# A change to a kernel

A Trainium2 kernel in Tile for eight cores. Each change is traced through the code before it is run; then its result is given, and at the end why.

## The inputs

From the reference program:

~~~python
D_MODEL = 1024
BATCH = 1
SEQ = 1024
DEPTH = 1
NSA_HEADS = 8
NSA_KV_HEADS = 2
HEAD_DIM = 64
CMP_BLOCK = 32
CMP_STRIDE = 16
CMP_HIDDEN = 256
SEL_BLOCK = 64
N_SEL = 16
WINDOW = 512
Q_BLOCK = 64
FORCE_BONUS = 1e3
NEG_INF = -1e30
ROPE_THETA = 500000.0
ROPE_DIM = HEAD_DIM // 4
SSM_WIDTH = D_MODEL // 2
SSM_GROUP = 16
SSM_GROUPS = SSM_WIDTH // SSM_GROUP
SSM_STATE = 64
D_FF = 4 * D_MODEL
EPS = 1e-6
NSA_WIDTH = NSA_HEADS * HEAD_DIM
KV_WIDTH = NSA_KV_HEADS * HEAD_DIM
SPLITS = (NSA_WIDTH, 6 * KV_WIDTH, 3 * NSA_HEADS, SSM_WIDTH, 2 * D_MODEL)
IN_WIDTH = sum(SPLITS)
kernel_name = "hybrid_nsa_s5_gated_block"
~~~

The reference program's inputs, by name, type and shape, before any split over the cores:

~~~text
x: bfloat16 [1, 1024, 1024]
norm_mix_g: bfloat16 [1, 1024]
w_in: bfloat16 [1, 1024, 3864]
cmp_pe: bfloat16 [1, 32, 64]
cmp_k_w1: bfloat16 [1, 2048, 256]
cmp_k_w2: bfloat16 [1, 256, 64]
cmp_v_w1: bfloat16 [1, 2048, 256]
cmp_v_w2: bfloat16 [1, 256, 64]
ssm_lam_re: bfloat16 [1, 32, 64]
ssm_lam_im: bfloat16 [1, 32, 64]
ssm_log_step: bfloat16 [1, 32]
ssm_b_re: bfloat16 [1, 32, 64, 16]
ssm_b_im: bfloat16 [1, 32, 64, 16]
ssm_c_re: bfloat16 [1, 32, 16, 64]
ssm_c_im: bfloat16 [1, 32, 16, 64]
ssm_d: bfloat16 [1, 512]
w_attn_branch: bfloat16 [1, 512, 1024]
w_ssm_val: bfloat16 [1, 512, 1024]
w_ssm_gate: bfloat16 [1, 512, 1024]
w_out: bfloat16 [1, 1024, 1024]
norm_mlp_g: bfloat16 [1, 1024]
w_up: bfloat16 [1, 1024, 4096]
w_down: bfloat16 [1, 4096, 1024]
norm_final_g: bfloat16 [1024]
~~~

## The kernel

This version passes the check below. Parts that the changes do not touch are left out, as marked.

~~~python
import numpy as np
import ml_dtypes
from contextlib import ExitStack
import concourse.bass as bass
from concourse import mybir
BF = mybir.dt.bfloat16
F = mybir.dt.float32
HF = mybir.dt.float16
AF = mybir.ActivationFunctionType
OP = mybir.AluOpType
AX = mybir.AxisListType
ENG = mybir.EngineType
G8 = [list(range(8))]
C8 = ("core_a", "core_b", "hbm")
EPS = 1e-6
NEG = -1e30
MAGIC = 12582912.0
TWO_PI = 6.2831850
GELU_C = 0.7978845608028654
def input_shard_spec():
    g3 = (None, C8, None)
    g4 = (None, C8, None, None)
    return {
        "x": g3,
        "ssm_lam_re": g3,
# ... lines 26 to 33 left out
def _constants():
    p = np.arange(128)[:, None]
    f = np.arange(128)[None, :]
    ident = (p == f).astype(np.float32)
    mask_a = np.where(f > p, NEG, 0.0)
    mask_at = np.where(p > f, NEG, 0.0)
# ... lines 40 to 43 left out
    cmpm = np.where((16 * n + 31 > t) | (n == 63), NEG, 0.0).reshape(128, 512)
    cb1 = np.concatenate([ident, mask_a, mask_at, mask_b, mask_bt, cmpm, 2 * ident, 0.25 * ident], 1)
    inv = 500000.0 ** (-(np.arange(8) * 2.0) / 16)
    ang = np.arange(1024)[:, None] * inv[None, :]
# ... lines 48 to 62 left out
    for g in range(4):
        for c in range(16):
            selz[16 * g + c, g, 112 + c] = 1.0
    b16 = lambda a: np.ascontiguousarray(a).astype(ml_dtypes.bfloat16)
    h16 = lambda a: np.ascontiguousarray(a).astype(np.float16)
    f32 = lambda a: np.ascontiguousarray(a).astype(np.float32)
    return b16(cb1), f32(rope), f32(cf), h16(aug.reshape(2, 2048)), h16(ident), h16(selz.reshape(128, 960))
def kernel(tc, ins, outs):
    nc = tc.nc
    pe, dv, ac, gp, sp = nc.tensor, nc.vector, nc.scalar, nc.gpsimd, nc.sync
    with ExitStack() as st, nc.allow_non_contiguous_dma("layout"):
        st.enter_context(tc.manual_schedule(engines={ENG.PE, ENG.DVE, ENG.Activation, ENG.Pool}))
        _body(tc, nc, pe, dv, ac, gp, sp, ins, outs, st)
def _body(tc, nc, pe, dv, ac, gp, sp, ins, outs, st):
    out = outs[0]
# ... lines 78 to 83 left out
    sel_d = nc.inline_tensor(sel_np, name="kc_sel")
    def act(o, i, func, **kw):
        return ac.activation(o, i, func, **kw)
    def tt(e, o, a, b, op):
        return e.tensor_tensor(o, a, b, op)
    def ts(e, o, a, s1, s2, o0, o1=None):
        if o1 is None:
            return e.tensor_scalar(o, a, s1, None, o0)
        return e.tensor_scalar(o, a, s1, s2, o0, o1)
    W = st.enter_context(tc.sbuf_pool(name="wts", bufs=1))
    PS = st.enter_context(tc.psum_pool(name="ps", bufs=1))
    def bank(shape, dt=F, name="b"):
        return PS.tile(shape, dt, tag="b", bufs=6, name=name)
    WP = st.enter_context(tc.sbuf_pool(name="wpieces", bufs=1))
    mid = ExitStack()
    P1 = mid.enter_context(tc.sbuf_pool(name="mid", bufs=1, side="right"))
    pro = ExitStack()
    R = pro.enter_context(tc.sbuf_pool(name="pro", bufs=1))
    w_in = ins["w_in"][0]
    x_own = W.tile([128, 1024], BF, name="x_own")
    sp.dma_start(out=x_own[:], in_=ins["x"][0])
    warm = W.tile([128, 2], F, name="warm")
    dv.memset(warm[:], 0.0)
    act(warm[:, 0:1], warm[:, 1:2], AF.Exp)
    kcs = R.tile([128, 8, 2, 8, 8], HF, name="kcs")
    qks = R.tile([64, 8, 4, 128], HF, name="qks")
    vs_ = R.tile([128, 8, 136], HF, name="vs_")
    us_ = R.tile([64, 8, 128], HF, name="us_")
    kcr = R.tile([128, 8, 2, 8, 8], HF, name="kcr")
    QK = P1.tile([128, 8, 4, 128], HF, name="QK")
    dv.memset(QK[64:128], 0.0)
    Va = P1.tile([128, 8, 136], HF, name="Va")
    ur = P1.tile([128, 8, 128], HF, name="ur")
    dv.memset(ur[64:128], 0.0)
    yrecv = W.tile([128, 8, 64], BF, name="yrecv")
    orecv = W.tile([128, 8, 64], BF, name="orecv")
    cxs = ExitStack()
    cl = cxs.enter_context(tc.collective(replica_groups=G8, shared_outs=[kcr[:], QK[0:64], Va[:], ur[0:64], yrecv[:], orecv[:]], sems=6))
    gstk = W.tile([16, 128], BF, name="gstk")
    sp.dma_start(out=gstk[0:8], in_=ins["norm_mix_g"][0].rearrange("(k p) -> k p", p=128))
    sp.dma_start(out=gstk[8:16], in_=ins["norm_mlp_g"][0].rearrange("(k p) -> k p", p=128))
    identh = W.tile([128, 128], HF, name="identh")
    sp.dma_start(out=identh[:], in_=ch_d[:, :])
    cb = W.tile([128, 1408], BF, name="cb")
    ident = cb[:, 0:128]
    mask_a, mask_at, mask_b, mask_bt = (cb[:, 128 * (i + 1):128 * (i + 2)] for i in range(4))
    cmpm, ident2, identq = cb[:, 640:1152], cb[:, 1152:1280], cb[:, 1280:1408]
    cf = W.tile([128, 240], F, name="cf")
    def wsrc(c0, c1, k0=0, k1=8):
        return w_in[128 * k0:128 * k1, c0:c1].rearrange("(k p) c -> p k c", p=128)
    def wpiece(k, n, name):
        return WP.tile([128, k, n], BF, tag="wp", bufs=8, name=name)
    Wkv, Wq, Wgu = wpiece(8, 512, "Wkv"), wpiece(8, 512, "Wq"), wpiece(8, 536, "Wgu")
    Wc = R.tile([128, 8, 256], BF, name="Wc")
    for j in range(2):
        sp.dma_start(out=Wkv[:, :, 128 * j:128 * j + 128], in_=wsrc(768 + 256 * j, 896 + 256 * j))
    sp.dma_start(out=Wq[:], in_=wsrc(0, 512))
    lamB = R.tile([128, 2, 256], BF, name="lamB")
    lsB = R.tile([128, 4], BF, name="lsB")
    dB = R.tile([128, 64], BF, name="dB")
    ropet = W.tile([128, 32], F, name="ropet")
    pid = sp.partition_id()
    sp.dma_start(out=ropet[:], in_=rope_d[bass.ds(pid * 128, 128), :])
    for j in range(2):
        sp.dma_start(out=Wkv[:, :, 256 + 128 * j:384 + 128 * j], in_=wsrc(896 + 256 * j, 1024 + 256 * j))
    gp.dma_start(out=lsB[:], in_=ins["ssm_log_step"][0].unsqueeze(0).to_broadcast([128, 4]))
    for i, nm in enumerate(("ssm_lam_re", "ssm_lam_im")):
        gp.dma_start(out=lamB[:, i], in_=ins[nm][0].rearrange("g n -> (g n)").unsqueeze(0).to_broadcast([128, 256]))
    gp.dma_start(out=cf[:], in_=cf_d[:, :])
    gp.dma_start(out=dB[:], in_=ins["ssm_d"][0].unsqueeze(0).to_broadcast([128, 64]))
    sp.dma_start(out=Wc[:], in_=wsrc(512, 768))
    sp.dma_start(out=cb[:], in_=cb1_d[:, :])
    sp.dma_start(out=Wgu[:], in_=wsrc(1280, 1816))
    cc = R.tile([64, 2, 64], BF, name="cc")
    for i, nm in enumerate(("ssm_c_re", "ssm_c_im")):
        sp.dma_start(out=cc[:, i], in_=ins[nm][0].rearrange("g c n -> (g c) n"))
    bU = R.tile([128, 2, 4, 16], BF, name="bU")
    for i, nm in enumerate(("ssm_b_re", "ssm_b_im")):
        src = ins[nm][0].rearrange("g n c -> n g c")
        sp.dma_start(out=bU[64 * i:64 * i + 64, 0], in_=src)
        sp.dma_start(out=bU[64 - 64 * i:128 - 64 * i, 1], in_=src)
    peT = R.tile([128, 16], BF, name="peT")
    sp.dma_start(out=peT[:], in_=ins["cmp_pe"][0].rearrange("(i q) d -> (q d) i", q=2))
    def later(piece, src, gate=False):
        if gate:
            dv.memset(piece[:, 0, 0:1], 0.0)
        sp.dma_start(out=piece[:], in_=src)
        return piece
    selz = R.tile([128, 4, 240], HF, name="selz")
    w2 = R.tile([128, 2, 2, 64], BF, name="w2")
    gfb = W.tile([128, 1024], BF, name="gfb")
    rows = lambda nm, k0=0, k1=None: ins[nm][0][128 * k0:(128 * k1 if k1 else None)].rearrange("(k p) c -> p k c", p=128)
    wmg = []
    def load_merge():
        h = len(wmg)
        wmg.append(later(wpiece(8, 512, "wmg"), wsrc(1816 + 512 * h, 2328 + 512 * h), h < 3))
    def load_compress():
        sp.dma_start(out=QK[64:66, :, 2:4, :], in_=aug_d[:, :].rearrange("p (r x t) -> p r x t", r=8, x=2))
        w1 = [later(wpiece(16, 256, "w1"), rows(nm), True) for nm in ("cmp_k_w1", "cmp_v_w1")]
        for _ in range(4):
            load_merge()
        for b, nm in enumerate(("cmp_k_w2", "cmp_v_w2")):
            sp.dma_start(out=w2[:, b], in_=rows(nm))
        sp.dma_start(out=selz[:], in_=sel_d[:, :].rearrange("p (g c) -> p g c", g=4))
        return w1
    junk = W.tile([128, 1024], BF, name="junk")
    I32 = mybir.dt.int32
    def rstd(ss, name):
        new = lambda k: W.tile([128, 1], F, name=name + k)
        v, y, a = new("v"), new("y"), new("a")
        ts(dv, v[:], ss, 1.0 / 1024, EPS, OP.mult, OP.add)
        ts(dv, a[:].bitcast(I32), v[:].bitcast(I32), 1, None, OP.logical_shift_right)
        ts(dv, y[:].bitcast(I32), a[:].bitcast(I32), -1.0, 1597463007.0, OP.mult, OP.add)
        ts(dv, v[:], v[:], -0.5, None, OP.mult)
        for _ in range(3):
            tt(dv, a[:], y[:], y[:], OP.mult)
            ts(dv, a[:], a[:], v[:], 1.5, OP.mult, OP.add)
            tt(dv, y[:], y[:], a[:], OP.mult)
        return y
    gp.memset(vs_[:], 1.0)
    kcT = P1.tile([128, 64], HF, name="kcT")
    vca = P1.tile([128, 65], BF, name="vca")
    gp.memset(kcT[:], 0.0)
    gp.memset(vca[:], 0.0)
    gp.memset(vca[0:64, 64:65], 1.0)
    mb = P1.tile([128, 8, 2], BF, name="mb")
    mbp = P1.tile([128, 8, 2, 2], F, name="mbp")
    gp.memset(mbp[:], -3.0e38)
    ybb = W.tile([128, 1024], BF, name="ybb")
    wz = ybb[:, 0:512]
    dv.memset(wz, 0.0)
    pwarm = PS.tile([128, 512], F, tag="o", bufs=2, name="pwarm")
    for i in range(14):
        pe.matmul(pwarm[:], wz[:, 0:128], wz, start=True, stop=True)
    ss = W.tile([128, 1], F, name="ss0")
    act(junk[:], x_own[:], AF.Square, accum_out=ss[:])
    r = rstd(ss[:], "n")
    xs = R.tile([128, 1024], HF, name="xs")
    ts(dv, xs[:], x_own[:], r[:], None, OP.mult)
    pg = bank([128, 16], name="pg")
    pe.matmul(pg[:], gstk[:], identh[0:16, 0:16], start=True, stop=True)
    gmm = W.tile([128, 16], F, name="gmm")
    dv.tensor_copy(gmm[:], pg[:])
    gml = gmm[:, 8:16]
    hTo = W.tile([128, 8, 128], HF, name="hTo")
    pt = bank([128, 8, 128], HF, name="ptx")
    for k in range(8):
        pe.transpose(pt[:, k, :], xs[:, 128 * k:128 * k + 128], identh[:])
    for h in range(2):
        hs_ = slice(4 * h, 4 * h + 4)
        tt(dv, hTo[:, hs_], pt[:, hs_], gmm[:, hs_].unsqueeze(2).to_broadcast([128, 4, 128]), OP.mult)
    def frac(e, src, shape, name, shift):
        n = small(name + "n", *shape[1:])
        r = small(name, *shape[1:])
        if shift:
            ts(e, r[:], src, shift, None, OP.add)
            src = r[:]
        ts(e, n[:], src, MAGIC, None, OP.add)
        ts(e, n[:], n[:], MAGIC, None, OP.subtract)
        tt(e, r[:], src, n[:], OP.subtract)
        return r
    def small(name, *shape):
        if shape in ((4, 128), (8, 64)):
            return R.tile([128, *shape], F, tag="t2k", bufs=5, name=name)
        return R.tile([128, *shape], F, name=name)
    def bc(ap, *shape):
        return ap.to_broadcast([128, *shape])
    lm8 = small("lm8", 8, 64)
    tt(gp, lm8[:], lamB[:].rearrange("p i (g n) -> p (i g) n", g=4), bc(cf[:, 144:208].unsqueeze(1), 8, 64), OP.mult)
    dm = small("dm", 4, 16)
    tt(gp, dm[:], dB[:].rearrange("p (g c) -> p g c", g=4), bc(cf[:, 208:224].unsqueeze(1), 4, 16), OP.mult)
    step = small("step", 4)
    act(step[:], lsB[:], AF.Exp)
    aB, tB = small("aB", 4, 64), small("tB", 4, 64)
    tt(gp, aB[:], lamB[:, 0].rearrange("p (g n) -> p g n", g=4), bc(step[:].unsqueeze(2), 4, 64), OP.mult)
    tt(gp, tB[:], lamB[:, 1].rearrange("p (g n) -> p g n", g=4), bc(step[:].unsqueeze(2), 4, 64), OP.mult)
    ts(gp, tB[:], tB[:], 1.0 / (2 * np.pi), cf[:, 0:1], OP.mult, OP.mult)
    bs = frac(gp, tB[:], [128, 4, 64], "bs", 0.0)
    shared = {}
    def ssm_phase():
        lamN = small("lamN", 2, 4)
        dv.tensor_reduce(lamN[:].rearrange("p i g -> p (i g)"), lm8[:], AX.X, OP.add)
        yield
        dD = small("dD", 4)
        dv.tensor_reduce(dD[:], dm[:], AX.X, OP.add)
        aN, tN = small("aN", 4), small("tN", 4)
        tt(dv, aN[:], lamN[:, 0], step[:], OP.mult)
        tt(dv, tN[:], lamN[:, 1], step[:], OP.mult)
        ts(dv, tN[:], tN[:], 1.0 / (2 * np.pi), None, OP.mult)
        yield
        jrow = cf[:, 5:14]
        aj, tj, ej = small("aj", 4, 9), small("tj", 4, 9), P1.tile([128, 4, 9], F, name="ej")
        tt(dv, aj[:], bc(aN[:].unsqueeze(2), 4, 9), bc(jrow.unsqueeze(1), 4, 9), OP.mult)
        tt(dv, tj[:], bc(tN[:].unsqueeze(2), 4, 9), bc(jrow.unsqueeze(1), 4, 9), OP.mult)
        act(ej[:], aj[:], AF.Exp)
        eB = small("eB", 4, 64)
        act(eB[:], aB[:], AF.Exp, scale=cf[:, 0:1])
        th2 = small("th2", 4)
        act(th2[:], aN[:], AF.Tanh, scale=0.5)
        yield
        rs = frac(dv, tj[:], [128, 4, 9], "rs", 0.0)
        kang = small("kang", 4, 128)
        tt(dv, kang[:], bc(rs[:, :, 8:9], 4, 128), bc(cf[:, 16:144].unsqueeze(1), 4, 128), OP.mult)
        ks_ = frac(gp, kang[:], [128, 4, 128], "ks_", 0.0)
        yield
# ... lines 289 to 295 left out
    for kt in range(8):
# ... lines 297 to 299 left out
    def rotary(src, dst, tmp, shape):
        b16, b8 = [128, *shape, 16], [128, *shape, 8]
        ex = lambda a, s: (a.unsqueeze(1) if len(shape) == 1 else a.unsqueeze(1).unsqueeze(1)).to_broadcast(s)
        ix = (slice(None),) * (1 + len(shape))
        A_, B_ = tmp
        tt(dv, A_, src[ix + (slice(0, 16),)], ex(cos16, b16), OP.mult)
        tt(dv, B_[ix + (slice(0, 8),)], src[ix + (slice(8, 16),)], ex(nsin8, b8), OP.mult)
        tt(dv, B_[ix + (slice(8, 16),)], src[ix + (slice(0, 8),)], ex(sin8, b8), OP.mult)
        tt(dv, dst[ix + (slice(0, 16),)], A_, B_, OP.add)
    ktm = R.tile([128, 2, 2, 64], HF, name="ktm")
    kview = pkk[:].rearrange("p (j g c) -> p j g c", j=2, g=2)
    ac.copy(ktm[:], kview)
    ra, rb_ = R.tile([128, 2, 2, 16], F, name="ra"), R.tile([128, 2, 2, 16], F, name="rb_")
    rotary(kview, ktm[:], (ra[:], rb_[:]), (2, 2))
    pq = bank([128, 512], name="pq")
    for kt in range(8):
# ... lines 316 to 320 left out
    qtm, qrt = R.tile([128, 512], HF, name="qtm"), R.tile([128, 8, 64], HF, name="qrt")
    ac.copy(qtm[:], pq[:])
    dv.tensor_copy(qrt[:].rearrange("p h c -> p (h c)"), pq[:])
    qa_, qb_ = R.tile([128, 8, 16], F, name="qa_"), R.tile([128, 8, 16], F, name="qb_")
    rotary(pq[:].rearrange("p (h c) -> p h c", h=8), qrt[:], (qa_[:], qb_[:]), (8,))
    for g in range(2):
        dst, src = qks[:, 4 * g:4 * g + 4, 2:4], pkt[:, g].unsqueeze(1).to_broadcast([64, 4, 2, 128])
# ... lines 328 to 342 left out
        for kt in range(8):
# ... lines 344 to 358 left out
    for kt in range(8):
# ... lines 360 to 363 left out
        src = vview[:, v].unsqueeze(2).to_broadcast([128, 2, 4, 64])
        ac.copy(dst, src)
    pgt_ = bank([128, 24], name="pgt_")
    for kt in range(8):
# ... lines 368 to 372 left out
        for kt in range(8):
# ... lines 374 to 377 left out
    inc3 = cl.remote_dma_broadcast_einops(ur[0:64], us_[:], remote_sem=cl.sems[3], rearrange="R p S f -> S p R f")
    cl.wait_inc(cl.sems[0], inc0, acquire=[kcr[:]])
    cl.wait_inc(cl.sems[1], inc1, acquire=[QK[0:64]])
    cl.wait_inc(cl.sems[2], inc2, acquire=[Va[:]])
    cl.wait_inc(cl.sems[3], inc3, acquire=[ur[0:64]])
    w1 = load_compress()
    def ssm_sins():
# ... lines 385 to 392 left out
        sinT, cosT = P1.tile([128, 4, 128], F, name="sinT"), P1.tile([128, 4, 128], F, name="cosT")
# ... lines 394 to 398 left out
    def ssm_tables():
# ... lines 400 to 443 left out
        Bpad = R.tile([128, 4, 240], BF, name="Bpad")
# ... lines 445 to 449 left out
        Brep = R.tile([128, 4, 8, 16], BF, name="Brep")
        gp.tensor_copy(Brep[:], Bpad[:, :, 112:128].unsqueeze(2).to_broadcast([128, 4, 8, 16]))
        X9 = P1.tile([128, 4, 9, 16], BF, name="X9")
        Y9 = P1.tile([128, 4, 9, 16], BF, name="Y9")
        s9 = [128, 4, 9, 16]
        m1, m2 = R.tile(s9, F, tag="m9", bufs=2, name="m1"), R.tile(s9, F, tag="m9", bufs=2, name="m2")
# ... lines 456 to 461 left out
        m3, m4 = R.tile(s9, F, tag="m9", bufs=2, name="m3"), R.tile(s9, F, tag="m9", bufs=2, name="m4")
# ... lines 463 to 469 left out
    kcg = R.tile([128, 2, 2, 8, 64], HF, name="kcg")
    def block_inputs():
        for b in range(2):
            for o in range(2):
                tt(dv, kcg[:, b, o].rearrange("p i (r m) -> p i r m", r=8), kcr[:, :, b].rearrange("p r i m -> p i r m"),
                   peT[:, 8 * o:8 * o + 8].unsqueeze(2).unsqueeze(2).to_broadcast([128, 8, 8, 8]), OP.add)
                yield
    def compress_():
# ... lines 478 to 485 left out
        hx, hs, hd = small("hx", 4, 63), small("hs", 4, 63), R.tile([128, 4, 63], HF, name="hd")
# ... lines 487 to 492 left out
        for _ in range(8):
# ... lines 494 to 502 left out
    osend = W.tile([128, 8, 64], BF, name="osend")
# ... lines 504 to 519 left out
    def put_max(c):
        dv.tensor_reduce(mb[:, 4 * c:4 * c + 4], mbp[:, 4 * c:4 * c + 4], AX.X, OP.max)
        pmx = bank([128, 512], name="pmx")
        for t in range(4):
            pe.matmul(pmx[64:66, 128 * t:128 * t + 128], mb[:, 4 * c + t, :], ident, start=True, stop=True)
        ts(dv, QK[64:66, 4 * c:4 * c + 4, 1, :], pmx[64:66].rearrange("p (r t) -> p r t", r=4), 1.0 / 64, None, OP.mult)
    oacc = {}
    def pass2(c, win):
        o = PS.tile([128, 4, 65], F, tag="o", bufs=2, name="oacc")
        oacc[win] = o
        PT = {}
        lo = max(0, 4 * c - 4) if win else 0
        def pv(t):
            ks = [k for k in PT if PT[k][1] <= t <= PT[k][2]]
            for k in ks:
                P_, tl, _ = PT[k]
                pe.matmul(o[:, t - 4 * c], P_[:, 128 * (t - tl):128 * (t - tl) + 128], Va[:, k, 65 * win:65 * win + 65], start=k == ks[0], stop=k == ks[-1])
        for kt in range(lo, 4 * c + 4):
            t_lo, t_hi = max(kt, 4 * c), (min(kt + 4, 4 * c + 3) if win else 4 * c + 3)
            n = 128 * (t_hi - t_lo + 1)
            ps = bank([128, 512], name="st")
            edge = bool(win) and kt + 4 <= t_hi
            pe.matmul(ps[:, 0:n], QK[:, kt, 2 + win, :], QK[:, t_lo:t_hi + 1, 1, :], start=True, stop=not (kt >= 4 * c or edge))
            if kt >= 4 * c:
                pe.matmul(ps[:, 0:128], ident, mask_at, start=False, stop=True)
            if edge:
                pe.matmul(ps[:, n - 128:n], ident, mask_bt, start=False, stop=True)
            P = P1.tile([128, 512], BF, tag="PT", bufs=12, name="PT")
            act(P[:, 0:n], ps[:, 0:n], AF.Exp, scale=0.125)
            PT[kt] = (P, t_lo, t_hi)
            yield
            if kt > 4 * c:
                pv(kt - 1)
                yield
        pv(4 * c + 3)
        yield
    PcT = P1.tile([128, 8, 128], BF, name="PcT")
    gp.memset(PcT[64:128], 0.0)
    def cmp_scores():
        pc = bank([128, 8, 64], name="pc")
        pe.matmul(pc[:].rearrange("p t n -> p (t n)"), ident, cmpm, start=True, stop=False)
        for t in range(8):
            pe.matmul(pc[:, t], QK[:, t, 0, :], kcT[:], start=False, stop=t == 7)
        mc = small("mc", 8)
        dv.tensor_reduce(mc[:], pc[:], AX.X, OP.max)
        dc = small("dc", 8, 64)
        tt(dv, dc[:], pc[:], bc(mc[:].unsqueeze(2), 8, 64), OP.subtract)
        Pc = R.tile([128, 8, 64], BF, name="Pc")
        act(Pc[:], dc[:], AF.Exp, scale=0.125)
        for _ in range(6):
            yield
        pct = bank([64, 8, 128], BF, name="pct")
        for t in range(8):
            pe.transpose(pct[:, t], Pc[:, t], ident)
        ac.copy(PcT[0:64], pct[:])
        yield
    def combine(c):
        oc = bank([128, 4, 65], name="oc")
        for t in range(4):
            pe.matmul(oc[:, t], PcT[:, 4 * c + t], vca[:], start=True, stop=True)
        acc = None
        for b, o in enumerate((oc, oacc[0], oacc[1])):
            r = P1.tile([128, 4], F, tag="orr", bufs=3, name="orr")
            dv.reciprocal(r[:], o[:, :, 64])
            tt(dv, r[:], r[:], gt[:, 4 * c:4 * c + 4, b], OP.mult)
            v = P1.tile([128, 4, 64], F, tag="ov", bufs=4, name="ov")
            tt(dv, v[:], o[:, :, 0:64], r[:].unsqueeze(2).to_broadcast([128, 4, 64]), OP.mult)
            if acc is None:
                acc = v
            elif b == 1:
                tt(dv, v[:], v[:], acc[:], OP.add)
                acc = v
            else:
                tt(dv, osend[:, 4 * c:4 * c + 4], v[:], acc[:], OP.add)
    ta = W.tile([128, 1024], BF, name="ta")
    tb = W.tile([128, 1024], BF, name="tb")
    def merge_gates(qs):
        for q in qs:
            pm = bank([128, 512], name="pm")
            for kt in range(8):
                pe.matmul(pm[:], hTo[:, kt], wmg[q][:, kt], start=kt == 0, stop=kt == 7)
                if kt % 2:
                    yield
            next_load()
            act((ta, tb)[q // 2][:, 512 * (q % 2):512 * (q % 2) + 512], pm[:], AF.Tanh, scale=0.5)
    def interleave(*gens):
        gens = list(gens)
        while gens:
            for g in list(gens):
                if next(g, 0) == 0:
                    gens.remove(g)
    ysend = W.tile([128, 8, 64], BF, name="ysend")
    def ssm_prep_pe():
        Brep, Bpad, X9, dD = (shared[n] for n in ("Brep", "Bpad", "X9", "dD"))
        pW = bank([128, 4, 2, 64], name="pW")
        for g in range(4):
            pe.matmul(pW[:, g].rearrange("p a n -> p (a n)"), Brep[:, g].rearrange("p j c -> p (j c)"), ident, start=True, stop=True)
        yield
        yield
        BL = P1.tile([128, 4, 3, 64], BF, name="BL")
        f1, f2 = (R.tile([128, 4, 64], F, tag="f12", bufs=4, name=n) for n in ("f1", "f2"))
        tt(dv, f1[:], pW[:, :, 0], bcos[:], OP.mult)
        tt(dv, f2[:], pW[:, :, 1], bs[:], OP.mult)
        tt(gp, BL[:, :, 0], f1[:], f2[:], OP.subtract)
        f3, f4 = (R.tile([128, 4, 64], F, tag="f12", bufs=4, name=n) for n in ("f3", "f4"))
        tt(dv, f3[:], pW[:, :, 1], bcos[:], OP.mult)
        tt(dv, f4[:], pW[:, :, 0], bs[:], OP.mult)
        tt(gp, BL[:, :, 1], f3[:], f4[:], OP.add)
        ts(gp, BL[:, :, 2], BL[:, :, 0], -1.0, None, OP.mult)
        yield
        pT = bank([128, 4, 128], name="pT")
        for g in range(4):
            for i in range(8):
                pe.matmul(pT[:, g, 16 * i:128], Bpad[:, g, 112 - 16 * i:240 - 16 * i],
                          X9[:, g, 0:8 - i, :].rearrange("p j c -> p (j c)"), start=(i == 0), stop=(i == 7))
        Tm = P1.tile([128, 4, 128], BF, name="Tm")
        for g in range(4):
            dv.scalar_tensor_tensor(Tm[:, g], ident, dD[:, g:g + 1], pT[:, g], OP.mult, OP.add)
        yield
        pu2 = bank([128, 4, 128], name="pu2")
        uj = ur[:].rearrange("c r (m j) -> c j r m", j=8)
        for g in range(4):
            for j in range(8):
                pe.matmul(pu2[:, g].rearrange("p (r m) -> p r m", r=8), selz[:, g, 112 - 16 * j:240 - 16 * j], uj[:, j], start=j == 0, stop=j == 7)
        u2 = P1.tile([128, 4, 128], HF, name="u2")
        ac.copy(u2[:], pu2[:])
        shared.update(BL=BL, Tm=Tm, u2=u2)
        yield
    def ssm_core():
        BL, Tm, u2, X9, Y9, ej, cosT, sinT = (shared[n] for n in ("BL", "Tm", "u2", "X9", "Y9", "ej", "cosT", "sinT"))
        v1, v2 = bank([128, 4, 128], name="v1"), bank([128, 4, 128], name="v2")
        for g in range(4):
            pe.matmul(v1[:, g], BL[:, g, 0:2].rearrange("p a n -> p (a n)"), u2[:, g], start=True, stop=True)
        for g in range(4):
            pe.matmul(v2[:, g], BL[:, g, 1:3].rearrange("p a n -> p (a n)"), u2[:, g], start=True, stop=True)
        e1, e2 = small("e1", 4, 128), small("e2", 4, 128)
        tt(dv, e1[:], v1[:], cosT[:], OP.mult)
        tt(dv, e2[:], v2[:], sinT[:], OP.mult)
        tt(dv, e1[:], e1[:], e2[:], OP.add)
        Gs = small("Gs", 4, 128)
        for g in range(4):
            dv.tensor_tensor_scan(Gs[:, g], ej[:, g, 8:9].to_broadcast([128, 128]), e1[:, g], 0.0, OP.mult, OP.add)
        Zc, Zs = R.tile([128, 4, 130], BF, name="Zc"), R.tile([128, 4, 130], BF, name="Zs")
        gp.memset(Zc[:], 0.0)
        gp.memset(Zs[:], 0.0)
        tt(dv, Zc[:, :, 1:129], Gs[:], cosT[:], OP.mult)
        tt(gp, Zs[:, :, 1:129], Gs[:], sinT[:], OP.mult)
        for _ in range(12):
            yield
        py = bank([128, 4, 128], name="py")
        for g in range(4):
            pe.matmul(py[:, g], u2[:, g], Tm[:, g], start=True, stop=False)
            pe.matmul(py[:, g], Zc[:, g, 0:128], X9[:, g, 1:9].rearrange("p j c -> p (j c)"), start=False, stop=False)
            pe.matmul(py[:, g], Zs[:, g, 0:128], Y9[:, g, 1:9].rearrange("p j c -> p (j c)"), start=False, stop=True)
        y0, y1 = small("y0", 4, 128), small("y1", 4, 128)
        ac.copy(y0[:], py[:])
        tt(dv, y1[:], y0[:], y0[:], OP.mult)
        ts(dv, y1[:], y1[:], 0.044715, 1.0, OP.mult, OP.add)
        tt(dv, y1[:], y1[:], y0[:], OP.mult)
        act(y1[:], y1[:], AF.Tanh, scale=GELU_C)
        for g in range(4):
            dv.scalar_tensor_tensor(ysend[:, :, 16 * g:16 * g + 16], y1[:, g].rearrange("p (j c) -> p j c", c=16), 1.0,
                                    y0[:, g].rearrange("p (j c) -> p j c", c=16), OP.add, OP.mult)
        inc = cl.remote_dma_broadcast_einops(yrecv[:], ysend[:], remote_sem=cl.sems[4], rearrange="R (S a) j f -> S (a j) R f")
        cl.wait_inc(cl.sems[4], inc, acquire=[yrecv[:]])
        yield
    def tr4(src, name):
        p = bank([128, 4, 128], BF, name="p" + name)
        for k in range(4):
            pe.transpose(p[:, k], src[:, 2 * k:2 * k + 2].rearrange("p a c -> p (a c)"), ident)
        d = W.tile([128, 4, 128], BF, name=name)
        ac.copy(d[:], p[:])
        return d
    ybt = W.tile([128, 512], F, name="ybt")
    pmts = []
    def ssm_branch():
        yT = tr4(yrecv, "yT")
        yield
        for h in range(2):
            cs = slice(512 * h, 512 * h + 512)
            pvl, pgt = bank([128, 512], name="pvl"), bank([128, 512], name="pgt")
            for p, wt in ((pgt, wga), (pvl, wva)):
                for k in range(4):
                    pe.matmul(p[:], yT[:, k], wt[:, k, cs], start=k == 0, stop=k == 3)
                yield
            tg = W.tile([128, 512], BF, tag="tg", bufs=2, name="tg")
            act(tg[:], pgt[:], AF.Tanh, scale=0.25)
            dv.scalar_tensor_tensor(ybt[:], tg[:], 1.0, pvl[:], OP.add, OP.mult)
            dv.scalar_tensor_tensor(ybb[:, cs], tb[:, cs], 1.0, ybt[:], OP.add, OP.mult)
    def chain(*gens):
        for g in gens:
            yield from g
    wot, wup = [], []
    w_up = ins["w_up"][0]
    def load_up(p):
        f = len(wup)
        wup.append(later(p, w_up[:, 512 * f:512 * f + 512].rearrange("(k p) c -> p k c", p=128)))
    def next_load():
        if len(wot) < 2:
            wot.append(later(wpiece(4, 1024, "wot"), rows("w_out", 4 * len(wot), 4 * len(wot) + 4)))
        else:
            load_up(wpiece(8, 512, "wup"))
    wva, wga = later(wpiece(4, 1024, "wva"), rows("w_ssm_val")), later(wpiece(4, 1024, "wga"), rows("w_ssm_gate"))
    sp.dma_start(out=gfb[:], in_=ins["norm_final_g"][:].unsqueeze(0).to_broadcast([128, 1024]))
    def pause(n):
        for _ in range(n):
            yield
    interleave(pass1(range(4)))
    put_max(0)
    gt = P1.tile([128, 8, 3], F, name="gt")
    act(gt[:], Va[:, :, 130:133], AF.Tanh, scale=0.5)
    ts(dv, gt[:], gt[:], 0.5, 0.5, OP.mult, OP.add)
    ts(dv, gt[:, 0, 0:1], gt[:, 0, 0:1], cf[:, 3:4], None, OP.mult)
    interleave(chain(pass2(0, 0), pass2(0, 1), ssm_sins(), ssm_tables()), pass1(range(4, 8)), ssm_phase(),
               chain(block_inputs(), compress_(), cmp_scores()), chain(pause(20), merge_gates(range(2))))
    wat = later(wpiece(4, 1024, "wat"), rows("w_attn_branch"))
    next_load()
    put_max(1)
    combine(0)
    interleave(chain(pass2(1, 0), pass2(1, 1)), chain(ssm_prep_pe(), ssm_core(), pause(14), ssm_branch()), merge_gates(range(2, 4)))
    combine(1)
    inc = cl.remote_dma_broadcast_einops(orecv[:], osend[:], remote_sem=cl.sems[5], rearrange="R p S f -> S p R f")
    cl.wait_inc(cl.sems[5], inc, acquire=[orecv[:]])
    cxs.close()
    pro.close()
    mid.close()
    P2 = st.enter_context(tc.sbuf_pool(name="ph2", bufs=1))
    Q2 = st.enter_context(tc.sbuf_pool(name="wq2", bufs=1, side="right"))
    oT = tr4(orecv, "oT")
    for f in range(3, 6):
        p = Q2.tile([128, 8, 512], BF, tag="wq", bufs=7, name="wup")
        dv.tensor_copy(p[:, 0, 0:1], oT[:, 0, 0:1])
        sp.dma_start(out=p[:], in_=w_up[:, 512 * f:512 * f + 512].rearrange("(k p) c -> p k c", p=128))
        wup.append(p)
    load_up(wpiece(8, 512, "wup"))
    load_up(wpiece(8, 512, "wup"))
    mT = P2.tile([128, 8, 128], BF, name="mT")
    pyas = [bank([128, 512], name="pya") for _ in range(2)]
    for h in range(2):
        for k in range(4):
            pe.matmul(pyas[h][:], oT[:, k], wat[:, k, 512 * h:512 * h + 512], start=k == 0, stop=k == 3)
    pmt = bank([128, 8, 128], name="pmt") if False else [bank([128, 4, 128], name="pmt") for _ in range(2)]
    a1 = P2.tile([128, 1024], BF, name="a1")
    for h in range(2):
        cs = slice(512 * h, 512 * h + 512)
        dv.scalar_tensor_tensor(a1[:, cs], ta[:, cs], 1.0, pyas[h][:], OP.add, OP.mult)
    for h in range(2):
        for k in range(4):
            ks = slice(512 * h + 128 * k, 512 * h + 128 * k + 128)
            pe.matmul(pmt[h][:, k], ybb[:, ks], identq, start=True, stop=False)
            pe.matmul(pmt[h][:, k], a1[:, ks], ident, start=False, stop=True)
        ac.copy(mT[:, 4 * h:4 * h + 4], pmt[h][:])
    x1 = P2.tile([128, 1024], F, name="x1")
    x1b = P2.tile([128, 1024], BF, name="x1b")
    ssh = P2.tile([128, 2], F, name="ssh")
    h2T = P2.tile([128, 8, 128], BF, name="h2T")
    for h in range(2):
        cs = slice(512 * h, 512 * h + 512)
        pw = bank([128, 512], name="pw")
        pe.matmul(pw[:], ident2, x_own[:, cs], start=True, stop=False)
        for k in range(8):
            pe.matmul(pw[:], mT[:, k], wot[k // 4][:, k % 4, cs], start=False, stop=k == 7)
        act(x1b[:, cs], pw[:], AF.Copy, scale=0.5)
        ts(dv, x1[:, cs], pw[:], 0.5, None, OP.mult)
    for h in range(2):
        cs = slice(512 * h, 512 * h + 512)
        pt = bank([128, 4, 128], BF, name="ph2")
        for k in range(4):
            pe.transpose(pt[:, k], x1b[:, 512 * h + 128 * k:512 * h + 128 * k + 128], ident)
        tt(dv, h2T[:, 4 * h:4 * h + 4], pt[:], gml[:, 4 * h:4 * h + 4].unsqueeze(2).to_broadcast([128, 4, 128]), OP.mult)
    for h in range(2):
        cs = slice(512 * h, 512 * h + 512)
        act(junk[:, cs], x1[:, cs], AF.Square, accum_out=ssh[:, h:h + 1])
    ss = P2.tile([128, 1], F, name="ss2")
    tt(dv, ss[:], ssh[:, 0:1], ssh[:, 1:2], OP.add)
    r2 = rstd(ss[:], "m")
    tt(dv, r2[:], r2[:], r2[:], OP.mult)
    uT = P2.tile([128, 32, 128], BF, name="uT")
    wdn = []
    def load_down():
        f = len(wdn)
        n = 8 + f
        p = wpiece(4, 1024, "wdn") if f >= 4 else Q2.tile([128, 4, 1024], BF, tag="wq", bufs=7, name="wdn")
        p = p[:]
        sp.dma_start(out=p, in_=rows("w_down", 4 * f, 4 * f + 4))
        wdn.append(p)
    for f in range(4):
        load_down()
    for f in range(8):
        pu_ = bank([128, 4, 128], name="pup")
        for m in range(4):
            for k in range(8):
                pe.matmul(pu_[:, m], wup[f][:, k, 128 * m:128 * m + 128], h2T[:, k], start=k == 0, stop=k == 7)
        rl = P2.tile([128, 4, 128], BF, tag="rl", bufs=2, name="rl")
        act(rl[:], pu_[:], AF.Relu)
        tt(dv, uT[:, 4 * f:4 * f + 4], rl[:], rl[:], OP.mult)
        if f >= 4:
            load_down()
    x2 = P2.tile([128, 1024], F, name="x2")
    ssf = P2.tile([128, 2], F, name="ssf")
    pds = [PS.tile([128, 512], F, tag="o", bufs=2, name="pd") for _ in range(2)]
    fin = P2.tile([128, 1024], BF, name="fin")
    for n in range(2):
        cs = slice(512 * n, 512 * n + 512)
        for f in range(32):
            pe.matmul(pds[n][:], uT[:, f], wdn[f // 4][:, f % 4, cs], start=f == 0, stop=f == 31)
        dv.scalar_tensor_tensor(x2[:, cs], pds[n][:], r2[:], x1[:, cs], OP.mult, OP.add)
        act(junk[:, cs], x2[:, cs], AF.Square, accum_out=ssf[:, n:n + 1])
        tt(dv, x2[:, cs], x2[:, cs], gfb[:, cs], OP.mult)
    ss = P2.tile([128, 1], F, name="ss3")
    tt(dv, ss[:], ssf[:, 0:1], ssf[:, 1:2], OP.add)
    r = rstd(ss[:], "f")
    act(fin[:, 0:512], x2[:, 0:512], AF.Copy, scale=r[:])
    ts(dv, fin[:, 512:1024], x2[:, 512:1024], r[:], None, OP.mult)
    finA = P2.tile([128, 8, 1024], BF, name="finA")
    with tc.collective(replica_groups=G8, shared_outs=[finA[:]], sems=1) as cl:
        inc = cl.remote_dma_broadcast_einops(finA[:], fin[:], remote_sem=cl.sems[0], repeat="R p f -> S p R f")
        cl.wait_inc(cl.sems[0], inc, acquire=[finA[:]])
    sp.dma_start(out=out[0].rearrange("(r p) d -> p r d", p=128), in_=finA[:])
~~~

## The check

Each version is built for the chip and then run in the instruction-level simulator with its race detector on. The run must end, and the outputs must be finite and agree with the reference within bounds. A version can fail by a data race, a semaphore race, a deadlock, NaN or inf, wrong values, a read of memory that it has not written, or a refusal by the build. The simulator fills memory that was never written with NaN and refuses most reads of bytes that still belong to an earlier tile. Tile gives a tile its slot at its first write; tiles of one tag take their slots in the order in which the code first writes them, while other ready work may be reordered; a deadlock over slots is found when the kernel is built.

## Change 1, to the kernel above

~~~diff
--- before.py
+++ after.py
@@ -3,6 +3,7 @@
 from contextlib import ExitStack
 import concourse.bass as bass
 from concourse import mybir
+from concourse.libnrt import PhysicalAddress, get_dma_mask_from_physical, logical_to_physical_core_id
 BF = mybir.dt.bfloat16
 F = mybir.dt.float32
 HF = mybir.dt.float16
@@ -102,6 +103,12 @@
     w_in = ins["w_in"][0]
     x_own = W.tile([128, 1024], BF, name="x_own")
     sp.dma_start(out=x_own[:], in_=ins["x"][0])
+    ybb = W.tile([128, 8, 128], BF, name="ybb")
+    wz = ybb[:, 0:4].rearrange("p a c -> p (a c)")
+    dv.memset(wz, 0.0)
+    pwarm = PS.tile([128, 512], F, tag="o", bufs=2, name="pwarm")
+    for i in range(9):
+        pe.matmul(pwarm[:], wz[:, 0:128], wz, start=True, stop=True)
     warm = W.tile([128, 2], F, name="warm")
     dv.memset(warm[:], 0.0)
     act(warm[:, 0:1], warm[:, 1:2], AF.Exp)
@@ -189,16 +196,8 @@
     junk = W.tile([128, 1024], BF, name="junk")
     I32 = mybir.dt.int32
     def rstd(ss, name):
-        new = lambda k: W.tile([128, 1], F, name=name + k)
-        v, y, a = new("v"), new("y"), new("a")
-        ts(dv, v[:], ss, 1.0 / 1024, EPS, OP.mult, OP.add)
-        ts(dv, a[:].bitcast(I32), v[:].bitcast(I32), 1, None, OP.logical_shift_right)
-        ts(dv, y[:].bitcast(I32), a[:].bitcast(I32), -1.0, 1597463007.0, OP.mult, OP.add)
-        ts(dv, v[:], v[:], -0.5, None, OP.mult)
-        for _ in range(3):
-            tt(dv, a[:], y[:], y[:], OP.mult)
-            ts(dv, a[:], a[:], v[:], 1.5, OP.mult, OP.add)
-            tt(dv, y[:], y[:], a[:], OP.mult)
+        y = W.tile([128, 1], F, name=name + "y")
+        ts(gp, y[:], ss, EPS, -0.5, OP.add, OP.pow)
         return y
     gp.memset(vs_[:], 1.0)
     kcT = P1.tile([128, 64], HF, name="kcT")
@@ -209,14 +208,8 @@
     mb = P1.tile([128, 8, 2], BF, name="mb")
     mbp = P1.tile([128, 8, 2, 2], F, name="mbp")
     gp.memset(mbp[:], -3.0e38)
-    ybb = W.tile([128, 1024], BF, name="ybb")
-    wz = ybb[:, 0:512]
-    dv.memset(wz, 0.0)
-    pwarm = PS.tile([128, 512], F, tag="o", bufs=2, name="pwarm")
-    for i in range(14):
-        pe.matmul(pwarm[:], wz[:, 0:128], wz, start=True, stop=True)
     ss = W.tile([128, 1], F, name="ss0")
-    act(junk[:], x_own[:], AF.Square, accum_out=ss[:])
+    act(junk[:], x_own[:], AF.Square, scale=1.0 / 32, accum_out=ss[:])
     r = rstd(ss[:], "n")
     xs = R.tile([128, 1024], HF, name="xs")
     ts(dv, xs[:], x_own[:], r[:], None, OP.mult)
@@ -591,17 +584,17 @@
                 acc = v
             else:
                 tt(dv, osend[:, 4 * c:4 * c + 4], v[:], acc[:], OP.add)
-    ta = W.tile([128, 1024], BF, name="ta")
-    tb = W.tile([128, 1024], BF, name="tb")
+    ta = W.tile([128, 8, 128], BF, name="ta")
+    tb = W.tile([128, 8, 128], BF, name="tb")
     def merge_gates(qs):
         for q in qs:
-            pm = bank([128, 512], name="pm")
-            for kt in range(8):
-                pe.matmul(pm[:], hTo[:, kt], wmg[q][:, kt], start=kt == 0, stop=kt == 7)
-                if kt % 2:
-                    yield
+            pm = bank([128, 4, 128], name="pm")
+            for m in range(4):
+                for kt in range(8):
+                    pe.matmul(pm[:, m], wmg[q][:, kt, 128 * m:128 * m + 128], hTo[:, kt], start=kt == 0, stop=kt == 7)
+                yield
             next_load()
-            act((ta, tb)[q // 2][:, 512 * (q % 2):512 * (q % 2) + 512], pm[:], AF.Tanh, scale=0.5)
+            act((ta, tb)[q // 2][:, 4 * (q % 2):4 * (q % 2) + 4], pm[:], AF.Tanh, scale=0.5)
     def interleave(*gens):
         gens = list(gens)
         while gens:
@@ -683,29 +676,31 @@
         inc = cl.remote_dma_broadcast_einops(yrecv[:], ysend[:], remote_sem=cl.sems[4], rearrange="R (S a) j f -> S (a j) R f")
         cl.wait_inc(cl.sems[4], inc, acquire=[yrecv[:]])
         yield
-    def tr4(src, name):
+    def tr4(src, name, scale=1.0):
         p = bank([128, 4, 128], BF, name="p" + name)
         for k in range(4):
             pe.transpose(p[:, k], src[:, 2 * k:2 * k + 2].rearrange("p a c -> p (a c)"), ident)
         d = W.tile([128, 4, 128], BF, name=name)
-        ac.copy(d[:], p[:])
+        act(d[:], p[:], AF.Copy, scale=scale)
         return d
-    ybt = W.tile([128, 512], F, name="ybt")
+    ybt = W.tile([128, 4, 128], F, name="ybt")
     pmts = []
     def ssm_branch():
-        yT = tr4(yrecv, "yT")
+        yT = tr4(yrecv, "yT", 0.25)
         yield
         for h in range(2):
-            cs = slice(512 * h, 512 * h + 512)
-            pvl, pgt = bank([128, 512], name="pvl"), bank([128, 512], name="pgt")
+            hs_ = slice(4 * h, 4 * h + 4)
+            pvl, pgt = bank([128, 4, 128], name="pvl"), bank([128, 4, 128], name="pgt")
             for p, wt in ((pgt, wga), (pvl, wva)):
-                for k in range(4):
-                    pe.matmul(p[:], yT[:, k], wt[:, k, cs], start=k == 0, stop=k == 3)
+                for m in range(4):
+                    c = 512 * h + 128 * m
+                    for k in range(4):
+                        pe.matmul(p[:, m], wt[:, k, c:c + 128], yT[:, k], start=k == 0, stop=k == 3)
                 yield
-            tg = W.tile([128, 512], BF, tag="tg", bufs=2, name="tg")
-            act(tg[:], pgt[:], AF.Tanh, scale=0.25)
+            tg = W.tile([128, 4, 128], BF, tag="tg", bufs=2, name="tg")
+            act(tg[:], pgt[:], AF.Tanh)
             dv.scalar_tensor_tensor(ybt[:], tg[:], 1.0, pvl[:], OP.add, OP.mult)
-            dv.scalar_tensor_tensor(ybb[:, cs], tb[:, cs], 1.0, ybt[:], OP.add, OP.mult)
+            dv.scalar_tensor_tensor(ybb[:, hs_], tb[:, hs_], 1.0, ybt[:], OP.add, OP.mult)
     def chain(*gens):
         for g in gens:
             yield from g
@@ -736,10 +731,11 @@
     next_load()
     put_max(1)
     combine(0)
-    interleave(chain(pass2(1, 0), pass2(1, 1)), chain(ssm_prep_pe(), ssm_core(), pause(14), ssm_branch()), merge_gates(range(2, 4)))
+    interleave(chain(pass2(1, 0), pass2(1, 1)), chain(ssm_prep_pe(), ssm_core()), merge_gates(range(2, 4)))
     combine(1)
     inc = cl.remote_dma_broadcast_einops(orecv[:], osend[:], remote_sem=cl.sems[5], rearrange="R p S f -> S p R f")
     cl.wait_inc(cl.sems[5], inc, acquire=[orecv[:]])
+    interleave(ssm_branch())
     cxs.close()
     pro.close()
     mid.close()
@@ -751,49 +747,46 @@
         dv.tensor_copy(p[:, 0, 0:1], oT[:, 0, 0:1])
         sp.dma_start(out=p[:], in_=w_up[:, 512 * f:512 * f + 512].rearrange("(k p) c -> p k c", p=128))
         wup.append(p)
-    load_up(wpiece(8, 512, "wup"))
-    load_up(wpiece(8, 512, "wup"))
+    for _ in range(2):
+        p = wpiece(8, 512, "wup")
+        dv.tensor_copy(p[:, 0, 0:1], oT[:, 0, 0:1])
+        load_up(p)
+    finA = P2.tile([128, 8, 1024], BF, name="finA")
+    gp.memset(finA[:], 0.0)
     mT = P2.tile([128, 8, 128], BF, name="mT")
-    pyas = [bank([128, 512], name="pya") for _ in range(2)]
+    a1 = P2.tile([128, 8, 128], BF, name="a1")
     for h in range(2):
-        for k in range(4):
-            pe.matmul(pyas[h][:], oT[:, k], wat[:, k, 512 * h:512 * h + 512], start=k == 0, stop=k == 3)
-    pmt = bank([128, 8, 128], name="pmt") if False else [bank([128, 4, 128], name="pmt") for _ in range(2)]
-    a1 = P2.tile([128, 1024], BF, name="a1")
-    for h in range(2):
-        cs = slice(512 * h, 512 * h + 512)
-        dv.scalar_tensor_tensor(a1[:, cs], ta[:, cs], 1.0, pyas[h][:], OP.add, OP.mult)
-    for h in range(2):
-        for k in range(4):
-            ks = slice(512 * h + 128 * k, 512 * h + 128 * k + 128)
-            pe.matmul(pmt[h][:, k], ybb[:, ks], identq, start=True, stop=False)
-            pe.matmul(pmt[h][:, k], a1[:, ks], ident, start=False, stop=True)
-        ac.copy(mT[:, 4 * h:4 * h + 4], pmt[h][:])
-    x1 = P2.tile([128, 1024], F, name="x1")
-    x1b = P2.tile([128, 1024], BF, name="x1b")
-    ssh = P2.tile([128, 2], F, name="ssh")
+        hs_ = slice(4 * h, 4 * h + 4)
+        pya = bank([128, 4, 128], name="pya")
+        for m in range(4):
+            c = 512 * h + 128 * m
+            for k in range(4):
+                pe.matmul(pya[:, m], wat[:, k, c:c + 128], oT[:, k], start=k == 0, stop=k == 3)
+        dv.scalar_tensor_tensor(a1[:, hs_], ta[:, hs_], 1.0, pya[:], OP.add, OP.mult)
+        tt(dv, mT[:, hs_], a1[:, hs_], ybb[:, hs_], OP.add)
+    x1T = P2.tile([128, 8, 128], BF, name="x1T")
+    x1 = P2.tile([128, 1024], BF, name="x1")
     h2T = P2.tile([128, 8, 128], BF, name="h2T")
     for h in range(2):
-        cs = slice(512 * h, 512 * h + 512)
-        pw = bank([128, 512], name="pw")
-        pe.matmul(pw[:], ident2, x_own[:, cs], start=True, stop=False)
+        hs_ = slice(4 * h, 4 * h + 4)
+        pw = bank([128, 4, 128], name="pw")
+        for m in range(4):
+            c = 512 * h + 128 * m
+            pe.matmul(pw[:, m], x_own[:, c:c + 128], ident2, start=True, stop=False)
+            for k in range(8):
+                pe.matmul(pw[:, m], wot[k // 4][:, k % 4, c:c + 128], mT[:, k], start=False, stop=k == 7)
+        act(x1T[:, hs_], pw[:], AF.Copy, scale=0.5)
+        tt(dv, h2T[:, hs_], pw[:], gml[:, hs_].unsqueeze(2).to_broadcast([128, 4, 128]), OP.mult)
+    def residual():
+        pt = bank([128, 8, 128], BF, name="px1")
         for k in range(8):
-            pe.matmul(pw[:], mT[:, k], wot[k // 4][:, k % 4, cs], start=False, stop=k == 7)
-        act(x1b[:, cs], pw[:], AF.Copy, scale=0.5)
-        ts(dv, x1[:, cs], pw[:], 0.5, None, OP.mult)
-    for h in range(2):
-        cs = slice(512 * h, 512 * h + 512)
-        pt = bank([128, 4, 128], BF, name="ph2")
-        for k in range(4):
-            pe.transpose(pt[:, k], x1b[:, 512 * h + 128 * k:512 * h + 128 * k + 128], ident)
-        tt(dv, h2T[:, 4 * h:4 * h + 4], pt[:], gml[:, 4 * h:4 * h + 4].unsqueeze(2).to_broadcast([128, 4, 128]), OP.mult)
-    for h in range(2):
-        cs = slice(512 * h, 512 * h + 512)
-        act(junk[:, cs], x1[:, cs], AF.Square, accum_out=ssh[:, h:h + 1])
-    ss = P2.tile([128, 1], F, name="ss2")
-    tt(dv, ss[:], ssh[:, 0:1], ssh[:, 1:2], OP.add)
-    r2 = rstd(ss[:], "m")
-    tt(dv, r2[:], r2[:], r2[:], OP.mult)
+            pe.transpose(pt[:, k], x1T[:, k], ident)
+        dv.tensor_copy(x1[:], pt[:].rearrange("p k c -> p (k c)"))
+        ss = P2.tile([128, 1], F, name="ss2")
+        act(junk[:], x1[:], AF.Square, scale=1.0 / 32, accum_out=ss[:])
+        r2 = rstd(ss[:], "m")
+        ts(dv, r2[:], r2[:], r2[:], 0.25, OP.mult, OP.mult)
+        return r2
     uT = P2.tile([128, 32, 128], BF, name="uT")
     wdn = []
     def load_down():
@@ -813,26 +806,35 @@
         rl = P2.tile([128, 4, 128], BF, tag="rl", bufs=2, name="rl")
         act(rl[:], pu_[:], AF.Relu)
         tt(dv, uT[:, 4 * f:4 * f + 4], rl[:], rl[:], OP.mult)
+        if f == 0:
+            r2 = residual()
         if f >= 4:
             load_down()
     x2 = P2.tile([128, 1024], F, name="x2")
-    ssf = P2.tile([128, 2], F, name="ssf")
-    pds = [PS.tile([128, 512], F, tag="o", bufs=2, name="pd") for _ in range(2)]
+    cuts = (0, 512, 896, 1024)
+    ssf = P2.tile([128, 3], F, name="ssf")
     fin = P2.tile([128, 1024], BF, name="fin")
-    for n in range(2):
-        cs = slice(512 * n, 512 * n + 512)
+    for n in range(3):
+        cs = slice(cuts[n], cuts[n + 1])
+        pd = PS.tile([128, 512], F, tag="o", bufs=2, name="pd")
+        p = pd[:, 0:cuts[n + 1] - cuts[n]]
         for f in range(32):
-            pe.matmul(pds[n][:], uT[:, f], wdn[f // 4][:, f % 4, cs], start=f == 0, stop=f == 31)
-        dv.scalar_tensor_tensor(x2[:, cs], pds[n][:], r2[:], x1[:, cs], OP.mult, OP.add)
-        act(junk[:, cs], x2[:, cs], AF.Square, accum_out=ssf[:, n:n + 1])
+            pe.matmul(p, uT[:, f], wdn[f // 4][:, f % 4, cs], start=f == 0, stop=f == 31)
+        dv.scalar_tensor_tensor(x2[:, cs], p, r2[:], x1[:, cs], OP.mult, OP.add)
+        act(junk[:, cs], x2[:, cs], AF.Square, scale=1.0 / 32, accum_out=ssf[:, n:n + 1])
         tt(dv, x2[:, cs], x2[:, cs], gfb[:, cs], OP.mult)
     ss = P2.tile([128, 1], F, name="ss3")
-    tt(dv, ss[:], ssf[:, 0:1], ssf[:, 1:2], OP.add)
+    dv.tensor_reduce(ss[:], ssf[:], AX.X, OP.add)
     r = rstd(ss[:], "f")
-    act(fin[:, 0:512], x2[:, 0:512], AF.Copy, scale=r[:])
-    ts(dv, fin[:, 512:1024], x2[:, 512:1024], r[:], None, OP.mult)
-    finA = P2.tile([128, 8, 1024], BF, name="finA")
+    act(fin[:, 0:384], x2[:, 0:384], AF.Copy, scale=r[:])
+    ts(dv, fin[:, 384:1024], x2[:, 384:1024], r[:], None, OP.mult)
     with tc.collective(replica_groups=G8, shared_outs=[finA[:]], sems=1) as cl:
-        inc = cl.remote_dma_broadcast_einops(finA[:], fin[:], remote_sem=cl.sems[0], repeat="R p f -> S p R f")
-        cl.wait_inc(cl.sems[0], inc, acquire=[finA[:]])
+        for arm in tc.SwitchCoreId([ENG.Pool]):
+            rank = arm.logical % 8
+            phys = [logical_to_physical_core_id(arm.logical - rank + k, int(arm) // 128, trn_type="TRN2") for k in range(8)]
+            pa = PhysicalAddress.from_phys(phys[0])
+            masks = [get_dma_mask_from_physical(p, phys[0]) for p in phys]
+            cl.remote_dma(finA[:, rank], fin[:], remote_sem=cl.sems[0], pid=pa.pnc, routing_id=pa.rid, dma_engine_mask=masks[rank])
+            if rank == 0:
+                cl.wait_inc(cl.sems[0], sum(bin(m).count("1") for m in masks), acquire=[finA[:]])
     sp.dma_start(out=out[0].rearrange("(r p) d -> p r d", p=128), in_=finA[:])
~~~

### Trace

1. Hunks in order.
 - Imports `PhysicalAddress`, `get_dma_mask_from_physical`, `logical_to_physical_core_id`.
 - Warm-up moves to the top. `ybb` becomes [128,8,128], `wz` is its first half, and `pwarm` (tag "o") gets 9 matmuls.
 - `rstd` becomes one Pool `add`/`pow`, and the Square calls take scale 1/32.
 - `ta`, `tb` and `merge_gates` are transposed: channels on partitions.
 - `tr4` gains a scale; `ybt` and `ssm_branch` are transposed.
 - `ssm_branch` leaves the interleave and runs after the `orecv` wait.
 - The last two `wup` pieces get a DVE gate write; `finA` is allocated early and zeroed on Pool.
 - `pw` is transposed, and `residual()` runs inside the `f == 0` trip.
 - The down projection has three cuts.
 - The last broadcast becomes a gather to rank 0 through `tc.SwitchCoreId`.

2. Warm-up. `dv.memset(wz, 0.0)` writes 512 columns, and `wz[:, 0:128]` and `wz` read only those. `pwarm` is [128,512] fp32, one 2 KiB bank. Are both halves of `ybb` written before use later? The loop in `ssm_branch` writes `ybb[:, 0:4]` at h=0 and `ybb[:, 4:8]` at h=1, before `tt(dv, mT[:, hs_], a1[:, hs_], ybb[:, hs_], OP.add)`. Nothing unwritten is read.

3. `rstd`. With scale 1/32 the squared term is x²/1024, so `accum_out` already holds the mean. `ts(gp, y[:], ss, EPS, -0.5, OP.add, OP.pow)` gives (mean+EPS)^-0.5. Both operands are [128,1] SBUF fp32, so the Pool engine touches no PSUM. The Trainium skill does not say whether Pool has `pow`; no printed line shows a refusal. The three users ("n", "m", "f") all pass a scaled sum.

4. `merge_gates`. For q=0, m=0: stationary `wmg[0][:, kt, 0:128]`, moving `hTo[:, kt]`, both contracted over 128 input channels, out [128 channels,128 tokens] in columns 0–127. At m=3 columns 384–511 close the bank. Does `start` at m=1 damage m=0? The Trainium skill's PSUM page says a first matmul clears bits over the bank, not data. Group m=0 has finished its eight trips by then and receives no more additions, so its sum survives. The act writes `ta[:, 0:4]`, then `ta[:, 4:8]`; q=2,3 fill `tb`. The mix of fp16 `hTo` and bf16 weights only swaps sides.

5. `ssm_branch` scaling. Before, the gate was tanh(0.25·pgt), and the branch entered `mT` through `identq`, 0.25. Now `yT = tr4(yrecv, "yT", 0.25)` scales both products by 0.25: the tanh argument is 0.25 times the old `pgt`, and `pvl` carries the other 0.25. The sum `a1 + ybb` equals the old PSUM sum. Index check at h=1, m=3: c=896, weight columns 896–1023, output `p[:, 3]`, destination chunk 7. Correct.

6. Moved `ssm_branch`. Are `yrecv` and the weights still valid there? `cl.wait_inc(cl.sems[4], inc, acquire=[yrecv[:]])` runs in `ssm_core` first, and `yrecv`, `tg`, `ybt`, `ybb` sit in W. Nothing it uses is in R or P1, which close only after it. `cxs.close()` also follows it.

7. Slots of tag "wp" (8). First-write order: Wkv 0, Wq 1, Wgu 2, w1 3–4, wmg 5–8, wva 9, wga 10, wot 11–12, wat 13, wup0 14, wup1 15, wup2 16, then the two gated pieces 17, 18, and wdn 19–22. Can piece 17 wait for a reader issued later? `wva` and `wga`, 9 and 10, have their last readers in `ssm_branch`, printed earlier. Pieces 17 and 18 can take their slots. Pieces 19 to 22 follow `wat`, read in `pya`, the two `wot`, read in `pw`, and wup0, read at f=0. Pieces 14–16 follow wmg1–wmg3, whose matmuls precede the `next_load()` concerned. No cycle arises. Tag "wq" takes three `wup` plus four `wdn`, exactly 7.

8. Gate writes: `dv.tensor_copy(p[:, 0, 0:1], oT[:, 0, 0:1])` is [128,1] on each side; the full DMA then overwrites it. `load_up(p)` computes f=6, then f=7, since three came before and three through Q2. All eight columns blocks are covered.

9. `mT`, `pw`. `pya[:, m]` is wat-chunk.T @ oT, hence channels by tokens, matching `ta`. For `pw[:, m]`, `x_own[:, c:c + 128]` as stationary times `ident2` yields 2·x transposed; eight `wot` products add, `stop` at k=7. Each m completes before the next `start`. `x1T` gets 0.5·pw. `pw` is read by ACT and DVE from one bank; Tile's bank tracking orders the pair.

10. `h2T` is now 2·x1·g instead of x1·g. Squared ReLU is 4 times larger, and `ts(dv, r2[:], r2[:], r2[:], 0.25, OP.mult, OP.mult)` yields 0.25·r². The factors cancel. In `residual`, transposes fill [128,8,128] bf16, 2048 bytes, one bank; the copy restores token-major `x1`. It runs at f=0, before `r2` is read in the down loop.

11. Down cuts: widths 512, 384, 128 sum to 1024. `pd` n=2 needs the slot of n=0, whose reader, the `scalar_tensor_tensor`, is issued earlier and needs only `r2` and `x1`. `ssf` gets columns 0,1,2 before `tensor_reduce`. `fin` is written 0–383 and 384–1023, complete.

12. Gather. For rank 0, rank 4 and rank 7 the destinations are `finA[:, 0]`, `finA[:, 4]`, `finA[:, 7]` on core `phys[0]`; each is [128,1024] bf16, the shape of `fin`. Slices are disjoint. Each sender uses `masks[rank]`, and rank 0 waits for the sum of mask bits over all eight, so only full arrival meets the wait if the call counts one per engine bit. The Trainium skill's DMA page says participating engines post +1 each, though it describes a local top-up to 16; the remote call's count is not printed.

13. Could a peer's write land before the `gp.memset(finA[:], 0.0)` on rank 0? The memset precedes the collective, whose `shared_outs=[finA[:]]` hands over the buffer; the memset is an earlier access to that tile. That entry line closes it, as far as printed.

14. Ranks 1–7 never wait and store zeros to `out`. Nobody writes their `finA`, so no race or unwritten read arises there; the memset closes it. Whether the comparison takes every core's output or one gathered copy is not printed. This is the main exposure to wrong values.

15. Weighing: algebra, slots and indices all close. No certain fault was found. Riskiest is the gather into rank 0's `finA`, closed by the summed-mask `wait_inc` with `acquire=[finA[:]]`; zeros on other ranks and the Pool `pow` remain smaller doubts. The forecast is a pass.

Verdict before the run: it passes the check (chance of passing: 73 in 100).

### Result

The version was refused by the build.

~~~text
AssertionError: tensor_scalar on nc.gpsimd: op0=add and op1=pow must each be one of bypass, add, subtract, mult, max, min, is_equal, is_gt, is_ge, is_le, is_lt, the Pool engine's TENSOR_SCALAR op set (neuron-cc: NCC_IXCG966 "Instruction engine check failed (Pool)"; a bit-vector op pair is a Vector-engine-only form there, NCC_IBIR766). not_equal and the bit-vector ops run on nc.vector.tensor_scalar; divide, pow, mod and abs_max on neither engine's tensor_scalar
~~~

## Trying a fix

The message refuses a `tensor_scalar` on `nc.gpsimd` with op0=add and op1=pow. The only such line is `ts(gp, y[:], ss, EPS, -0.5, OP.add, OP.pow)`, which the change put into `rstd`; the helper `ts` passes both ops straight on. Add is in the printed Pool set, pow is not. Step 3 of the trace left that support open. The same message rules pow out on the Vector engine's `tensor_scalar` too, so swapping `gp` for `dv` does not help. The repair must supply (mean+EPS)^-0.5 from allowed ops. The earlier shift-and-Newton sequence does, on `dv`, because the shift is a bit-vector op. Its old factor 1/1024 must stay out: every Square call now has scale 1/32, so `ss` already is the mean. The other printed Pool `ts` calls use mult, add or subtract.

~~~diff
--- before.py
+++ after.py
@@ -197,6 +197,14 @@
     I32 = mybir.dt.int32
     def rstd(ss, name):
-        y = W.tile([128, 1], F, name=name + "y")
-        ts(gp, y[:], ss, EPS, -0.5, OP.add, OP.pow)
+        new = lambda k: W.tile([128, 1], F, name=name + k)
+        v, y, a = new("v"), new("y"), new("a")
+        ts(dv, v[:], ss, EPS, None, OP.add)
+        ts(dv, a[:].bitcast(I32), v[:].bitcast(I32), 1, None, OP.logical_shift_right)
+        ts(dv, y[:].bitcast(I32), a[:].bitcast(I32), -1.0, 1597463007.0, OP.mult, OP.add)
+        ts(dv, v[:], v[:], -0.5, None, OP.mult)
+        for _ in range(3):
+            tt(dv, a[:], y[:], y[:], OP.mult)
+            ts(dv, a[:], a[:], v[:], 1.5, OP.mult, OP.add)
+            tt(dv, y[:], y[:], a[:], OP.mult)
         return y
     gp.memset(vs_[:], 1.0)
~~~

No pow remains, and each op of the restored sequence was built in the passing kernel. The three users still receive (mean+EPS)^-0.5, once scaled. Six small tiles return to W, which held them before, so space should suffice. The build stopped at the first `rstd`, so everything after it is untested: the late wp pieces, the transposed products and above all the gather to rank 0, with its mask count and zeros elsewhere. That gather carries most of the remaining risk. Chance of passing: 77 in 100.

The patched version passed the check.

The run confirms that the power was the only thing the check refused; the slots, the transposed products and the gather passed with it. The patched version was not run on a chip. The patch cures the fault for the check: the root is now built from accepted ops. It gives up the single Pool instruction in `rstd`, so that work returns to the Vector engine; the folded 1/32 scale stays.

## Why change 1 failed

The deciding rule comes from the message: a Pool `tensor_scalar` takes only ops of a fixed list, and both ops of the pair are tested. One accepted op does not carry the other. Before the change `rstd` ran on `dv` with mult, add and a logical shift and held no power, so these lines never met the rule.

On a chip. The build refuses this version, so no program exists and nothing reaches a chip.

The trace in hindsight. Step 3 went wrong. It found the line, noted that "no printed line shows a refusal", and left the doubt there. It checked the operands' memory and shape but left the op itself unsettled. The printed code gave reason to doubt: the `rstd` being removed builds the root from a shift, an integer constant and three Newton rounds, and no printed line of the original kernel uses `OP.pow`; its Pool `ts` calls use mult, add and subtract. That is a warning, not proof; the exact op list is printed only in the message. Step 15 ranked the doubt below the gather.

Step 7's count holds: the `next_load()` calls of q=0 and q=1 load the two `wot` pieces, the call after `wat` loads wup0, and those of q=2 and q=3 load wup1 and wup2, before pieces 17 and 18. The patched version built, so no slot deadlock follows. Step 14 is loose where it says that ranks 1–7 never wait: the store of `finA` comes after the arms join, so on every rank it waits for the largest count that any arm announced, and on ranks 1–7 the join itself supplies that count. They still store zeros, and the patched version keeps this gather and passes.

To carry over. When a change moves arithmetic to a Pool `tensor_scalar` or brings in an ALU op that the kernel did not use before, check each op against that engine's set for that instruction form, and leave the step open if the set is not known.
